# Transformer layer: two gated FFNs, three attention branches, gated merge

A Trainium2 kernel in raw Bass, and a series of changes to it. Each change is traced through the code, then its result is given.

The kernel streams 128-row weight units through two `raw` slots; ACT copies each into one of four `w_hi` slots (`split_hi`), DVE writes the remainder into `w_lo` (`split_lo`), and PE forms each product from three hi/lo matmuls in `ps`. Each FFN runs 11 groups of two tiles: PE does `gate_up` for one group and then `down` for the group before it, while ACT applies Silu and DVE forms the gated tiles and adds the down products into `xT` in `add_down`. Norms split across three engines: ACT squares, DVE sums the squares, PE sums over partitions, and ACT applies Ln and Exp. Between the FFNs come projections, stick-breaking, dilated and memory attention, and a gated merge. All order between engines is by hand-counted semaphores such as `hi_done`, `split_done`, `unit_done`, `sq_done`, `acc_done` and `down_added`.

## The inputs

The reference program's inputs, by name, type and shape:

~~~text
x: float32 [1, 1024, 1024]
mem: float32 [1, 256, 1024]
rel_bias: float32 [32, 6]
ffn1_norm: float32 [1, 1024]
ffn1_w_gu: float32 [1, 1024, 5632]
ffn1_w_down: float32 [1, 2816, 1024]
mix_norm: float32 [1, 1024]
mem_norm: float32 [1, 1024]
w_in: float32 [1, 1024, 5632]
w_mem_kv: float32 [1, 1024, 512]
dil_q_gain: float32 [1, 64]
dil_k_gain: float32 [1, 64]
x_q_gain: float32 [1, 64]
x_k_gain: float32 [1, 64]
w_br_sb: float32 [1, 384, 1024]
w_br_dil: float32 [1, 128, 1024]
w_br_x: float32 [1, 256, 1024]
w_out: float32 [1, 1024, 1024]
ffn2_norm: float32 [1, 1024]
ffn2_w_gu: float32 [1, 1024, 5632]
ffn2_w_down: float32 [1, 2816, 1024]
~~~

## The kernel

This version passes the check below. Parts that the changes do not touch are left out, as marked.

~~~python
from contextlib import ExitStack
import numpy as np
import concourse.bass as bass
from concourse import mybir
P = 128
D = 1024
S = 1024
DT = D // P
FF = 2816
FT = FF // P
MEM = 256
MB = MEM // P
HD = 64
HS, HDL, HX = 6, 6, 4
NG = 3
EPS = 1e-6
NEG = -1e30
GT = 2
NGRP = FT // GT
NRAW, NW = 2, 4
AHEAD = 2
BODY = 6 * GT
U_MEM = 0
U_FFN1 = U_MEM + 4
FFN_UNITS = 3 * FT
U_SB = U_FFN1 + FFN_UNITS
U_DIL = U_SB + 9
U_QX = U_DIL + 9
U_MERGE = U_QX + 2
U_OUT = U_MERGE + 4 * DT
U_FFN2 = U_OUT + DT
UNITS = U_FFN2 + FFN_UNITS
BR = (HS * HD + 2 * HD + HX * HD) // P
BR_OF = ((0, 3), (3, 4), (4, 6))
STRIP = 15 * P
G2_AT, G0_AT, G1_AT = 0, 8 * P, 10 * P
DIL = ((128, 1), (512, 4), (2048, 16))
TOE = 1152
F32 = mybir.dt.float32
F32R = mybir.dt.float32r
ALU = mybir.AluOpType
ACT = mybir.ActivationFunctionType
AX = mybir.AxisListType
PROJ = [("norm", MEM), ("norm", MEM), ("turn", MEM), ("turn", MEM)]
PROJ += [("copy", S), ("copy", S), ("turn", S)] * 3
PROJ += [("norm", S)] * 6 + [("turn", S)] * 3 + [("norm", S)] * 2
PR_SB, PR_DIL, PR_QX = 4, 13, 22
def count_before(kinds, n):
    return sum(k in kinds for k, _ in PROJ[:n])
def bank_pieces(lo, hi):
    return [(a, b) for a, b in ((lo, min(hi, 512)), (max(lo, 512), hi)) if a < b]
def layer(nc, x, mem, weights, gains, head_gains, rel_bias, consts, onehot, out):
    ctx = ExitStack()
    with ctx:
        base = -(-nc.sbuf_base // 64) * 64
        def at(name, off, shape, dt=F32):
            return nc.alloc_sbuf_tensor_at(name, shape, dt, offset=base + off)
        def sem(name):
            return ctx.enter_context(nc.semaphore(name))
        K = 1024
        XT = 0
        HH, HL = 32 * K, 64 * K
        RAW = 96 * K
        WH, WL = RAW + 4 * K * NRAW, RAW + 4 * K * (NRAW + NW)
        MISC = WL + 4 * K * NW
        AR = MISC + 10 * K
# ... lines 67 to 137 left out
        ps = ctx.enter_context(nc.psum_tensor("ps", [P, 4, 1024], F32))
        x_keep = nc.dram_tensor("x_keep", (P, DT * S), F32, kind="Internal").ap()
        toe_keep = nc.dram_tensor("toe_keep", (2, P, NG * TOE), F32, kind="Internal").ap()
# ... lines 141 to 172 left out
        y_turned, y_ready, y_out = sem("y_turned"), [sem("y_ready0"), sem("y_ready1")], [sem("y_out0"), sem("y_out1")]
        def after(eng, s, value):
            if not isinstance(value, int) or value > 0:
                eng.wait_ge(s, value)
        def at_turn(k, i, step=BODY):
            return k if i is None else step * i + k
        def o_tile(i):
            return o_sb[:, i, :] if i < 3 else o_dil[:, :] if i == 3 else o_x[:, i - 4, :]
        def merged_tile(m):
            return merged[:, m, :] if m < 6 else merged2[:, m - 6, :]
        def v_dil(g):
            return d_v[:, g] if g < 2 else d_v2
        def proj_dest(n):
            if n < 2:
                return mkT[:, n, :]
            if n < 4:
                return mv[:, :, (n - 2) * P:(n - 1) * P]
            if n < PR_DIL:
                return (sb_q[:, :], sb_k[:, :], sb_v[:, :, :])[(n - 4) % 3]
            if n < PR_DIL + 6:
                return d_qk[:, n - PR_DIL, :]
            if n < PR_QX:
                return v_dil(n - PR_DIL - 6)[:, :, :]
            return x_q[:, n - PR_QX, :]
        def proj_gain(n):
            return 3 if n < 2 else 0 if n < PR_DIL + 3 else 1 if n < PR_QX else 2
        def sum_count(s):
            head, i = divmod(s, 8)
            return head * 13 + (1 + 2 * i if i < 7 else 13)
        def ps_flat(lo, hi):
            return ps[:, 0:2, :].rearrange("p a b -> p (a b)")[:, lo:hi]
        def d_chunks(n):
            return sum(-(-len(dilated_plan(i % 8)[1]) // 4) for i in range(n))
# ... lines 206 to 243 left out
        @block.scalar
        def _(act):
            def split_hi(k, i=None):
                if i is None and k >= UNITS:
                    return
                act.wait_ge(raw_in[k % NRAW], 16 * (at_turn(k // NRAW, i, BODY // NRAW) + 1))
                after(act, unit_done, at_turn(k, i) - NW + 1)
                nc.scalar.activation(w_hi[:, k % NW].rearrange("p a b -> p (a b)"), raw[:, k % NRAW, :],
                                     ACT.Copy).then_inc(hi_done, 1)
            def square(r, k):
                sq, acc, rB, hf = norm_bufs[r // 2]
                if k > 2:
                    act.wait_ge(acc_done, 7 * r + k - 2)
                nc.scalar.activation(sq[:, k % 2, :] if k else acc[:], xT[:, k, :], ACT.Square).then_inc(sq_done, 1)
            def norm(r):
                sq, acc, rB, hf = norm_bufs[r // 2]
                act.wait_ge(ss_done, r + 1)
                nc.scalar.activation(rB[:], ps[:, 0, :], ACT.Ln, bias=eps_d[:, 0:1]).then_inc(ln_done, 1)
                act.wait_ge(ln_done, r + 1)
                nc.scalar.activation(rB[:], rB[:], ACT.Exp, scale=-0.5).then_inc(rstd_done, 1)
                for k in range(DT):
                    act.wait_ge(hf_done, 8 * r + k + 1)
                    nc.scalar.activation(h_hi[:, k, :], hf[:, k % 2, :], ACT.Copy).then_inc(h_hi_done, 1)
            def ffn_tile(k, t, i=None):
                split_hi(k + AHEAD, i)
                act.wait_ge(unit_done, at_turn(k, i) + 1)
                after(act, glu_done, at_turn(t, i, 2 * GT) - 1)
                nc.scalar.activation(silu[:, t % 2, :], ps[:, 0, :], ACT.Silu).then_inc(silu_done, 1)
                split_hi(k + 1 + AHEAD, i)
            def ffn(f, u0):
                t0, u1 = FT * f, u0 + 2 * GT
                for q in range(GT):
                    ffn_tile(u0 + 2 * q, t0 + q)
                with act.Fori(0, (NGRP - 1) // 2) as i:
                    for half in range(2):
                        k = u1 + 3 * GT * half
                        for q in range(GT):
                            ffn_tile(k + 2 * q, t0 + GT * (1 + half) + q, i)
                        for q in range(GT):
                            split_hi(k + 2 * GT + q + AHEAD, i)
                for q in range(GT):
                    split_hi(u0 + FFN_UNITS - GT + q + AHEAD)
            def proj(n, u):
                split_hi(u + AHEAD)
                kind, w = PROJ[n]
                if kind == "norm":
                    i = count_before(("norm",), n)
                    act.wait_ge(pr_copied, n + 1)
                    if i:
                        act.wait_ge(pr_aux, count_before(("norm", "turn"), n))
                    nc.scalar.activation(pr_sq[:, 0:w], proj_dest(n), ACT.Square).then_inc(pr_sq_done, 1)
            def proj_aux(n):
                kind, w = PROJ[n]
                if kind == "norm":
                    i, a = count_before(("norm",), n), count_before(("norm", "turn"), n)
                    act.wait_ge(pr_aux, a + 1)
                    after(act, pr_final, a)
                    nc.scalar.activation(pr_rs[:, 0:w], ps[:, 3, 0:w], ACT.Ln, bias=eps_h[:, 0:1]).then_inc(pr_ln, 1)
                    act.wait_ge(pr_ln, i + 1)
                    nc.scalar.activation(pr_rs[:, 0:w], pr_rs[:, 0:w], ACT.Exp, scale=-0.5).then_inc(pr_rstd, 1)
            def projections(n0, n1, u0):
                for n in range(n0, n1):
                    proj(n, u0 + n - n0)
                    if n > n0:
                        proj_aux(n - 1)
                proj_aux(n1 - 1)
            act.wait_ge(mem_in, 16)
            for b in range(MB):
                if b:
                    act.wait_ge(m_ss_done, b)
                nc.scalar.activation(m_sq[:], m_nat[:, b, :], ACT.Square, accum_out=m_ss[:, b:b + 1]).then_inc(m_ss_done, 1)
            act.wait_ge(m_ss_done, MB)
            act.wait_ge(consts_ready, 2)
            nc.scalar.activation(m_rs[:], m_ss[:], ACT.Ln, bias=eps_d[:, 0:1]).then_inc(m_rs_done, 1)
            act.wait_ge(m_rs_done, 1)
            nc.scalar.activation(m_rs[:], m_rs[:], ACT.Exp, scale=-0.5).then_inc(m_rs_done, 1)
            act.wait_ge(toe_kept, NG + 1)
            for hh in range(2):
                act.dma_start(toe_keep[hh:hh + 1, :, :], toe[hh:hh + 1, :].unsqueeze(1).to_broadcast([1, P, NG * TOE])
                              ).then_inc(toe_out, 16)
            for k in range(DT):
                act.wait_ge(mT_done, k + 1)
                nc.scalar.activation(mT_hi[:, k, :], mT[:, k, :], ACT.Copy).then_inc(mT_hi_done, 1)
            split_hi(0)
            split_hi(1)
            projections(0, 4, U_MEM)
            act.wait_ge(xT_done, 8)
            for k in range(DT):
                square(0, k)
            norm(0)
            ffn(0, U_FFN1)
            for k in range(DT):
                act.wait_ge(down_added, DT * (NGRP - 1) + k + 1)
                square(1, k)
            norm(1)
            act.wait_ge(h_ready, 16)
            act.dma_start(x_keep[:, :], xT[:, :, :].rearrange("p k s -> p (k s)")).then_inc(x_kept, 16)
            def sb_explog(s):
                a = (7 - s % 8) * P
                act.wait_ge(sb_z, s + 1)
                after(act, sb_sp_ready, s - 1)
                nc.scalar.activation(sb_l[:, s % 2, a:], ps[:, s % 2, a:], ACT.Abs).then_inc(sb_abs, 1)
                act.wait_ge(sb_abs, s + 1)
                nc.scalar.activation(sb_l[:, s % 2, a:], sb_l[:, s % 2, a:], ACT.Exp, scale=-1.0).then_inc(sb_exp, 1)
                act.wait_ge(sb_exp, s + 1)
                nc.scalar.activation(sb_l[:, s % 2, a:], sb_l[:, s % 2, a:], ACT.Ln, bias=1.0).then_inc(sb_ln, 1)
            def sb_weights(s):
                a = (7 - s % 8) * P
                act.wait_ge(sb_cum, s + 1)
                after(act, sb_av, s - 1)
                nc.scalar.activation(sb_a[:, s % 2, a:], ps[:, s % 2, a:], ACT.Exp).then_inc(sb_a_ready, 1)
            for pair in range(3):
# ... lines 356 to 369 left out
            for n in range(16):
# ... lines 371 to 378 left out
                for c in range(-(-len(blocks) // 4)):
                    w = min(4, len(blocks) - 4 * c) * P
                    act.wait_ge(d_turned, chunks + 1)
                    after(act, d_pv, chunks - 1)
                    nc.scalar.activation(d_pT[:, chunks % 2, 0:w], ps[:, 2, (chunks % 2) * 512:(chunks % 2) * 512 + w],
                                         ACT.Copy).then_inc(d_pT_ready, 1)
# ... lines 385 to 397 left out
            for m in range(DT):
                u = U_MERGE + 4 * m
                for b in range(3):
                    split_hi(u + b + AHEAD)
                    act.wait_ge(unit_done, u + b + 1)
                    if b:
                        after(act, gated_sum, 2 * (m - 1) + b)
                    else:
                        after(act, gated, 3 * (m - 1) + 1)
                    nc.scalar.activation(gate[:, b, :], ps[:, b, :], ACT.Sigmoid).then_inc(gate_done, 1)
                split_hi(u + 3 + AHEAD)
            act.wait_ge(gated_sum, 16)
            act.dma_start(x_back[:, :, :].rearrange("p k s -> p (k s)"), x_keep[:, :]).then_inc(x_back_in, 16)
            for m in range(DT):
                nc.scalar.activation(h_hi[:, m, :], merged_tile(m), ACT.Copy).then_inc(mg_hi_done, 1)
            for m in range(DT):
                split_hi(U_OUT + m + AHEAD)
                act.wait_ge(x_added, m + 1)
                square(2, m)
            norm(2)
            ffn(1, U_FFN2)
            for b in range(0, 8, 2):
                act.wait_ge(y_turned, b + 1)
                after(act, y_out[0], 16 * (b // 2))
                nc.scalar.activation(y_nat[:, 0, :], ps[:, 0, :], ACT.Copy).then_inc(y_ready[0], 1)
        def d_out(dve, n):
            hh, b = divmod(n, 8)
            dve.wait_ge(d_pv, d_chunks(n + 1))
            nc.vector.tensor_copy(o_dil[hh * HD:hh * HD + HD, b * P:(b + 1) * P],
                                  ps[hh * HD:hh * HD + HD, 3, (n % 2) * 512:(n % 2) * 512 + P]).then_inc(d_o, 1)
        @block.vector
        def _(dve):
            def split_lo(k, i=None):
                if i is None and k >= UNITS:
                    return
                dve.wait_ge(hi_done, at_turn(k, i) + 1)
                nc.vector.tensor_tensor(w_lo[:, k % NW].rearrange("p a b -> p (a b)"), raw[:, k % NRAW, :],
                                        w_hi[:, k % NW].rearrange("p a b -> p (a b)").bitcast(F32),
                                        ALU.subtract).then_inc(split_done, 1)
            def square_sum(r, k):
                sq, acc, rB, hf = norm_bufs[r // 2]
                dve.wait_ge(sq_done, 8 * r + k + 1)
                if k > 1:
                    dve.wait_ge(acc_done, 7 * r + k - 1)
                nc.vector.tensor_tensor(acc[:], acc[:], sq[:, k % 2, :], ALU.add).then_inc(acc_done, 1)
            def norm_rest(r, gain):
                sq, acc, rB, hf = norm_bufs[r // 2]
                dve.wait_ge(rstd_done, r + 1)
                for k in range(DT + 1):
                    if k < DT:
                        if k > 1:
                            dve.wait_ge(h_ready, 8 * r + k - 1)
                        nc.vector.scalar_tensor_tensor(out=hf[:, k % 2, :], in0=xT[:, k, :], scalar=g32[:, gain, k:k + 1],
                                                       in1=rB[:], op0=ALU.mult, op1=ALU.mult).then_inc(hf_done, 1)
                    if k:
                        dve.wait_ge(h_hi_done, 8 * r + k)
                        nc.vector.tensor_tensor(h_lo[:, k - 1, :], hf[:, (k - 1) % 2, :],
                                                h_hi[:, k - 1, :].bitcast(F32), ALU.subtract).then_inc(h_ready, 1)
            def glu_tile(k, t, slot, i=None):
                split_lo(k - 1 + AHEAD, i)
                split_lo(k + AHEAD, i)
                count = at_turn(t, i, 2 * GT)
                dve.wait_ge(unit_done, at_turn(k, i) + 1)
                dve.wait_ge(silu_done, count + 1)
                after(dve, a_ready, count - 1)
                nc.vector.scalar_tensor_tensor(out=glu[:, t % 2, :], in0=silu[:, t % 2, :], scalar=0.5, in1=ps[:, 1, :],
                                               op0=ALU.mult, op1=ALU.mult).then_inc(glu_done, 1)
                dve.wait_ge(glu_done, count + 1)
                nc.vector.tensor_copy(a_hi[:, slot, :], glu[:, t % 2, :]).then_inc(a_hi_done, 1)
                dve.wait_ge(a_hi_done, count + 1)
                nc.vector.tensor_tensor(a_lo[:, slot, :], glu[:, t % 2, :], a_hi[:, slot, :].bitcast(F32),
                                        ALU.subtract).then_inc(a_ready, 1)
            def add_down(g, k, i=None, finish=None):
                for m in range(DT):
                    if m < DT - 1:
                        dve.wait_ge(down_done, at_turn((DT - 1) * g + m + 1, i, 2 * (DT - 1)))
                    else:
                        dve.wait_ge(unit_done, at_turn(k + 1, i))
                    nc.vector.tensor_tensor(xT[:, m, :], xT[:, m, :], ps[:, 2 + m % 2, :], ALU.add).then_inc(down_added, 1)
                    if finish:
                        finish(m)
            def ffn(f, u0, finish=None):
                t0, g0, u1 = FT * f, NGRP * f, u0 + 2 * GT
                for q in range(GT):
                    glu_tile(u0 + 2 * q + 1, t0 + q, q)
                with dve.Fori(0, (NGRP - 1) // 2) as i:
                    for half in range(2):
                        k = u1 + 3 * GT * half
                        for q in range(GT):
                            glu_tile(k + 2 * q + 1, t0 + GT * (1 + half) + q, GT * (1 - half) + q, i)
                        for q in range(GT):
                            split_lo(k + 2 * GT + q + AHEAD, i)
                        add_down(g0 + half, k + 3 * GT - 1, i)
                for q in range(GT):
                    split_lo(u0 + FFN_UNITS - GT + q + AHEAD)
                add_down(g0 + NGRP - 1, u0 + FFN_UNITS - 1, None, finish)
            def proj(n, u):
                split_lo(u + AHEAD)
                kind, w = PROJ[n]
                dve.wait_ge(unit_done, u + 1)
                if kind == "turn":
                    after(dve, pr_aux, count_before(("norm", "turn"), n))
                    nc.vector.tensor_copy(pr_vT[:, 0:w], ps[:, n % 2, 0:w]).then_inc(pr_copied, 1)
                elif kind == "copy" and (n - PR_SB) % 3 == 0:
                    nc.vector.tensor_scalar(proj_dest(n), ps[:, n % 2, :], HD ** -0.5, None, ALU.mult).then_inc(pr_copied, 1)
                else:
                    nc.vector.tensor_copy(proj_dest(n), ps[:, n % 2, 0:w]).then_inc(pr_copied, 1)
            def proj_aux(n):
                kind, w = PROJ[n]
                i, a = count_before(("norm",), n), count_before(("norm", "turn"), n)
                if kind == "norm":
                    dve.wait_ge(pr_rstd, i + 1)
                    c = proj_gain(n)
                    nc.vector.scalar_tensor_tensor(out=proj_dest(n), in0=proj_dest(n), scalar=hg[:, c:c + 1],
                                                   in1=pr_rs[:, 0:w], op0=ALU.mult, op1=ALU.mult).then_inc(pr_final, 1)
                elif kind == "turn":
                    dve.wait_ge(pr_aux, a + 1)
                    nc.vector.tensor_copy(proj_dest(n), ps[:, 2, 0:w].rearrange("p (b c) -> p b c", c=P)).then_inc(pr_final, 1)
            def projections(n0, n1, u0):
                for n in range(n0, n1):
                    proj(n, u0 + n - n0)
                    if n > n0:
                        proj_aux(n - 1)
                proj_aux(n1 - 1)
# ... lines 522 to 544 left out
            for k in range(DT):
                dve.wait_ge(mT_hi_done, k + 1)
                nc.vector.tensor_tensor(mT_lo[:, k, :], mT[:, k, :], mT_hi[:, k, :].bitcast(F32),
                                        ALU.subtract).then_inc(mT_split, 1)
            split_lo(0)
            split_lo(1)
            projections(0, 4, U_MEM)
            for b in range(8):
                dve.wait_ge(x_turned, b + 1)
                nc.vector.tensor_copy(xT[:, :, b * P:(b + 1) * P], ps[:, b % 2, :].rearrange("p (k s) -> p k s", s=P)
                                      ).then_inc(xT_done, 1)
            for k in range(1, DT):
                square_sum(0, k)
            norm_rest(0, 0)
            dve.wait_ge(toe_out, 32)
            ffn(0, U_FFN1, lambda m: square_sum(1, m - 1) if m > 1 else None)
            square_sum(1, DT - 1)
            norm_rest(1, 1)
            def sb_softplus(s):
                a = (7 - s % 8) * P
                dve.wait_ge(sb_ln, s + 1)
                if s >= 2:
                    dve.wait_ge(sb_cum, s - 1)
                    dve.wait_ge(sb_sum_ready, sum_count(s - 2))
                nc.vector.scalar_tensor_tensor(out=sb_sp[:, s % 2, a:], in0=ps[:, s % 2, a:], scalar=0.0,
                                               in1=sb_l[:, s % 2, a:], op0=ALU.max, op1=ALU.add).then_inc(sb_soft, 1)
                dve.wait_ge(sb_soft, s + 1)
                nc.vector.tensor_tensor(sb_sp[:, s % 2, a:a + P], sb_sp[:, s % 2, a:a + P], causal,
                                        ALU.mult).then_inc(sb_sp_ready, 1)
            def sb_out(head):
                r = (head % 2) * HD
                dve.wait_ge(sb_av, 8 * head + 8)
                nc.vector.tensor_copy(o_sb[r:r + HD, head // 2, :], ps[r:r + HD, 2, :]).then_inc(sb_o, 1)
# ... lines 578 to 590 left out
            for n in range(16):
# ... lines 592 to 599 left out
                if len(segs) == 1:
                    nc.vector.tensor_tensor_reduce(d_p[:, n % 2, lo:hi], ps_flat(lo, hi), bias[:, hh, lo:hi], 1.0, -3e38,
                                                   ALU.add, ALU.max, b_max[:, 0:1]).then_inc(d_biased, 1)
                else:
                    for c, d in segs:
                        nc.vector.tensor_tensor(d_p[:, n % 2, c:d], ps_flat(c, d), bias[:, hh, c:d], ALU.add).then_inc(d_gap, 1)
                    nc.vector.memset(d_p[:, n % 2, segs[0][1]:segs[1][0]], NEG).then_inc(d_gap, 1)
                    gap_done += 3
                    dve.wait_ge(d_gap, gap_done)
                    nc.vector.tensor_reduce(b_max[:, 0:1], d_p[:, n % 2, lo:hi], AX.X, ALU.max).then_inc(d_biased, 1)
                dve.wait_ge(d_biased, n + 1)
                nc.vector.tensor_scalar(b_nmax[:], b_max[:], -1.0, None, ALU.mult).then_inc(d_negmax, 1)
                dve.wait_ge(d_exp, n + 1)
                after(dve, d_prob, n)
                nc.vector.reciprocal(b_rden[:], b_den[:]).then_inc(d_rden, 1)
                dve.wait_ge(d_rden, n + 1)
# ... lines 616 to 621 left out
            for n in range(8):
# ... lines 623 to 625 left out
                dve.wait_ge(xa_z, n + 1)
                after(dve, xa_prob, n)
                nc.vector.tensor_reduce(x_max[:], z, AX.X, ALU.max).then_inc(xa_max, 1)
                dve.wait_ge(xa_max, n + 1)
                if n:
# ... lines 631 to 647 left out
            for m in range(DT):
                u = U_MERGE + 4 * m
                for q in range(4):
                    split_lo(u + q + AHEAD)
                for b in range(3):
                    pair = (3, 0, 1)[b]
                    dve.wait_ge(gate_done, 3 * m + b + 1)
                    if b < 2:
                        dve.wait_ge(br_done, 2 * m + b + 1)
                    else:
                        dve.wait_ge(unit_done, u + 4)
                    to = merged_tile(m) if b == 0 else gate[:, b, :]
                    nc.vector.tensor_tensor(to, gate[:, b, :], ps[:, pair, :], ALU.mult).then_inc(gated, 1)
                for b in range(1, 3):
# ... lines 662 to 666 left out
                dve.wait_ge(mg_hi_done, m + 1)
                nc.vector.tensor_tensor(h_lo[:, m, :], merged_tile(m), h_hi[:, m, :].bitcast(F32),
                                        ALU.subtract).then_inc(mg_split, 1)
            dve.wait_ge(x_back_in, 16)
            dve.wait_ge(mg_split, DT)
            for m in range(DT):
                split_lo(U_OUT + m + AHEAD)
                dve.wait_ge(unit_done, U_OUT + m + 1)
                nc.vector.tensor_tensor(xT[:, m, :], x_back[:, m, :], ps[:, 2 + m % 2, :], ALU.add).then_inc(x_added, 1)
                if m > 1:
                    square_sum(2, m - 1)
            square_sum(2, DT - 1)
            norm_rest(2, 2)
            ffn(1, U_FFN2)
            for b in range(1, 8, 2):
                dve.wait_ge(y_turned, b + 1)
                after(dve, y_out[1], 16 * (b // 2))
                nc.vector.tensor_copy(y_nat[:, 1, :], ps[:, 1, :]).then_inc(y_ready[1], 1)
        @block.tensor
        def _(pe):
            def mm(o, a, b, start, stop):
                return pe.matmul(o, a, b, start=start, stop=stop, skip_group_check=True)
            def product(pair, slot, hi, lo, width, tiles=DT, w0=0, there=None):
                halves = [(c, min(c + 512, width)) for c in range(0, width, 512)]
                for k in range(tiles):
                    if there:
                        there(k)
                    first, final = k == 0, k == tiles - 1
                    for c, d in halves:
                        mm(ps[:, pair, c:d], w_hi[:, slot, w0 + k, :], hi(k)[:, c:d], first, False)
                        mm(ps[:, pair, c:d], w_hi[:, slot, w0 + k, :], lo(k)[:, c:d], False, False)
                    for c, d in halves:
                        last = mm(ps[:, pair, c:d], w_lo[:, slot, w0 + k, :], hi(k)[:, c:d], False, final)
                return last
            def hh(k):
                return h_hi[:, k, :]
            def hl(k):
                return h_lo[:, k, :]
            def gate_up(k, t, i=None, there=None):
                for part in range(2):
                    pe.wait_ge(split_done, at_turn(k, i) + part + 1)
                    after(pe, (silu_done, glu_done)[part], at_turn(t, i, 2 * GT))
                    product(part, (k + part) % NW, hh, hl, S, there=there if part == 0 else None).then_inc(unit_done, 1)
            def down(g, k, slot, i=None):
                pe.wait_ge(split_done, at_turn(k, i) + GT)
                pe.wait_ge(a_ready, at_turn(GT * g, i, 2 * GT) + GT)
                for m in range(DT):
                    pair = 2 + m % 2
                    if m >= 2 or i is None:
                        pe.wait_ge(down_added, at_turn(DT * g, i, 2 * DT) + m - 1)
                    for q in range(GT):
                        s = (k + q) % NW
                        for c in (0, 512):
                            mm(ps[:, pair, c:c + 512], w_hi[:, s, m, :], a_hi[:, slot + q, c:c + 512], q == 0, False)
                            mm(ps[:, pair, c:c + 512], w_hi[:, s, m, :], a_lo[:, slot + q, c:c + 512], False, False)
                        for c in (0, 512):
                            last = mm(ps[:, pair, c:c + 512], w_lo[:, s, m, :], a_hi[:, slot + q, c:c + 512], False, q == GT - 1)
                    if m < DT - 1:
                        last.then_inc(down_done, 1)
                    else:
                        last.then_inc(unit_done, GT)
            def ffn(f, u0, r):
                t0, g0, u1 = FT * f, NGRP * f, u0 + 2 * GT
                gate_up(u0, t0, there=lambda k: pe.wait_ge(h_ready, 8 * r + k + 1))
                for q in range(1, GT):
                    gate_up(u0 + 2 * q, t0 + q)
                with pe.Fori(0, (NGRP - 1) // 2) as i:
                    for half in range(2):
                        k = u1 + 3 * GT * half
                        for q in range(GT):
                            gate_up(k + 2 * q, t0 + GT * (1 + half) + q, i)
                        down(g0 + half, k + 2 * GT, GT * half, i)
                down(g0 + NGRP - 1, u0 + FFN_UNITS - GT, 0)
            def norm_sum(r):
                acc = norm_bufs[r // 2][1]
                pe.wait_ge(acc_done, 7 * r + 7)
                for c in (0, 512):
                    last = mm(ps[:, 0, c:c + 512], ones, acc[:, c:c + 512], True, True)
                last.then_inc(ss_done, 1)
            def proj(n, u, hi, lo, there=None):
                kind, w = PROJ[n]
                pe.wait_ge(split_done, u + 1)
                if n >= 2:
                    pe.wait_ge(pr_copied, n - 1)
                product(n % 2, u % NW, hi, lo, w, there=there).then_inc(unit_done, 1)
            def proj_aux(n):
                kind, w = PROJ[n]
                i, a = count_before(("norm",), n), count_before(("norm", "turn"), n)
                if kind == "norm":
                    pe.wait_ge(pr_sq_done, i + 1)
                    after(pe, pr_final, a)
                    for c in range(0, w, 512):
                        d = min(w, c + 512)
                        last = mm(ps[:, 3, c:d], head_ones, pr_sq[:, c:d], True, True)
                    last.then_inc(pr_aux, 1)
                elif kind == "turn":
                    pe.wait_ge(pr_copied, n + 1)
                    after(pe, pr_final, a)
                    for b in range(w // P):
                        last = pe.transpose(ps[:, 2, b * P:(b + 1) * P], pr_vT[:, b * P:(b + 1) * P], ident)
                    last.then_inc(pr_aux, 1)
            def projections(n0, n1, u0, hi, lo, there=None):
                for n in range(n0, n1):
                    proj(n, u0 + n - n0, hi, lo, there if n == n0 else None)
                    if n > n0:
                        proj_aux(n - 1)
                proj_aux(n1 - 1)
# ... lines 774 to 791 left out
            pe.wait_ge(mT_done, DT)
            projections(0, 4, U_MEM, lambda k: mT_hi[:, k, :], lambda k: mT_lo[:, k, :],
                        there=lambda k: pe.wait_ge(mT_split, k + 1))
            pe.wait_ge(pr_copied, 4)
            pe.wait_ge(pr_final, 4)
            for b in range(8):
                pe.wait_ge(x_in[b], 16)
                if b >= 2:
                    pe.wait_ge(xT_done, b - 1)
                for k in range(DT):
                    last = pe.transpose(ps[:, b % 2, k * P:(k + 1) * P], x_nat[:, b, k * P:(k + 1) * P], ident)
                last.then_inc(x_turned, 1)
            norm_sum(0)
            ffn(0, U_FFN1, 0)
            norm_sum(1)
            def sb_scores(s):
                head, j = s // 8, 7 - s % 8
                r = (head % 2) * HD
                after(pe, sb_a_ready, s - 1)
                for c, d in bank_pieces(j * P, S):
                    last = mm(ps[:, s % 2, c:d], sb_k[r:r + HD, j * P:(j + 1) * P], sb_q[r:r + HD, c:d], True, False)
                last.then_inc(sb_z, 1)
            def sb_cumulate(s):
                j = 7 - s % 8
                pe.wait_ge(sb_sp_ready, s + 1)
                if j < 7:
                    pe.wait_ge(sb_sum_ready, sum_count(s - 1))
                for c, d in bank_pieces(j * P, S):
                    mm(ps[:, s % 2, c:d], neg_tri, sb_sp[:, s % 2, c:d], False, False)
                for c, d in bank_pieces((j + 1) * P, S):
                    mm(ps[:, s % 2, c:d], neg_ones, sb_sum[:, s % 2, c:d], False, False)
                mm(ps[:, s % 2, j * P:(j + 1) * P], ident, neg_mask, False, True).then_inc(sb_cum, 1)
            def sb_values(s):
                head, j = s // 8, 7 - s % 8
                r = (head % 2) * HD
                pe.wait_ge(sb_a_ready, s + 1)
                if j == 7:
                    after(pe, sb_o, head)
                for c, d in bank_pieces(j * P, S):
                    last = mm(ps[r:r + HD, 2, c:d], sb_v[:, j, r:r + HD], sb_a[:, s % 2, c:d], j == 7 or (j == 3 and c < 512), j == 0)
                last.then_inc(sb_av, 1)
            for pair in range(3):
                there = (lambda k: pe.wait_ge(h_ready, 8 + k + 1)) if pair == 0 else None
                after(pe, sb_o, 2 * pair)
                projections(PR_SB + 3 * pair, PR_SB + 3 * pair + 3, U_SB + 3 * pair, hh, hl, there)
                pe.wait_ge(pr_copied, PR_SB + 3 * pair + 3)
                pe.wait_ge(pr_final, count_before(("norm", "turn"), PR_SB + 3 * pair + 3))
                s0 = 16 * pair
                sb_scores(s0)
# ... lines 841 to 848 left out
            projections(PR_DIL, PR_QX, U_DIL, hh, hl)
            pe.wait_ge(pr_copied, PR_QX)
            pe.wait_ge(pr_final, count_before(("norm", "turn"), PR_QX))
            def d_scores(n):
                head, b = divmod(n, 8)
# ... lines 854 to 895 left out
            projections(PR_QX, PR_QX + 2, U_QX, hh, hl)
            pe.wait_ge(pr_copied, PR_QX + 2)
            pe.wait_ge(pr_final, count_before(("norm", "turn"), PR_QX + 2))
            for n in range(8):
                h, half = divmod(n, 2)
# ... lines 901 to 918 left out
            for m in range(DT):
                u = U_MERGE + 4 * m
                for b in range(3):
# ... lines 922 to 924 left out
                    if m and b == 2:
                        pe.wait_ge(gate_done, 3 * m)
                    product(b, (u + b) % NW, hh, hl, S).then_inc(unit_done, 1)
                pe.wait_ge(split_done, u + 4)
                if m == 0:
                    pe.wait_ge(o_split, BR)
                for b in range(3):
# ... lines 932 to 936 left out
                    product((3, 0, 1)[b], (u + 3) % NW, lambda k: oM_hi[:, k0 + k, :], lambda k: oM_lo[:, k0 + k, :], S,
                            tiles=k1 - k0, w0=k0).then_inc(br_done if b < 2 else unit_done, 1)
            for m in range(DT):
                u = U_OUT + m
                pe.wait_ge(split_done, u + 1)
                if m >= 2:
                    pe.wait_ge(x_added, m - 1)
                product(2 + m % 2, u % NW, hh, hl, S, there=(lambda k: pe.wait_ge(mg_split, k + 1)) if m == 0 else None
                        ).then_inc(unit_done, 1)
            norm_sum(2)
            ffn(1, U_FFN2, 2)
            pe.wait_ge(down_added, 16 * NGRP)
            for b in range(8):
                after(pe, y_ready[b % 2], b // 2)
# ... lines 951 to 953 left out
def dilated_plan(b):
    g2 = [((7 - b + k) * P, 2, k) for k in range(b + 1)]
    g0 = [(G0_AT + (k - b + 1) * P, 0, k) for k in range(max(b - 1, 0), b + 1)]
    g1 = [(G1_AT + i * P, 1, b - i) for i in range(min(b, 4) + 1)]
    end = G1_AT + (min(b, 4) + 1) * P
    segs = [((7 - b) * P, end)] if b else [(7 * P, 8 * P), (9 * P, end)]
    return segs, g2 + g0 + g1
def dilated_windows():
    back = TOE - 1 - P
    return ([(2, G2_AT, 8 * P, back - 7 * P), (0, G0_AT, 2 * P, back - P)]
            + [(1, G1_AT + i * P, P, back - i * P) for i in range(5)])
def t5_bucket(dist):
    exact, last, farthest = 16, 31, 2048
    if dist < exact:
        return dist
    f = np.float32
    large = exact + int(f(np.log(f(dist) / f(exact))) / f(np.log(farthest / exact)) * f(exact))
    return min(large, last)
def bias_onehot():
    t = np.zeros((33, NG, TOE), np.float32)
    for g, (w, d) in enumerate(DIL):
        for x in range(TOE):
            dist = S - 1 - x
            ok = 0 <= dist <= w and dist % d == 0
            t[t5_bucket(dist) if ok else 32, g, x] = 1.0
    return t.reshape(33, NG * TOE)
def constants():
    i, j = np.arange(P)[:, None], np.arange(P)[None, :]
    one = np.ones((P, P))
    tiles = [i == j, -1.0 * (i >= j), -one, one, i // HD == j // HD, i < j, NEG * (i >= j)]
    return np.ascontiguousarray(np.stack([np.asarray(t, np.float32) for t in tiles], axis=1))
def column_units(w, tiles):
    n = w.shape[0] // P
    return [w[:, c * P:(c + 1) * P].reshape(n, P, P).transpose(1, 0, 2).reshape(P, n * P) for c in tiles]
def swiglu_units(w_gu, w_down):
    def gu(g):
        return column_units(w_gu, [c for t in range(GT * g, GT * g + GT) for c in (t, FT + t)])
    def down(g):
        return [w_down[f * P:(f + 1) * P] for f in range(GT * g, GT * g + GT)]
    units = gu(0)
    for g in range(1, NGRP):
        units += gu(g) + down(g - 1)
    return units + down(NGRP - 1)
def weight_units(w_mem_kv, f1_gu, f1_down, w_in, w_br, w_out, f2_gu, f2_down):
    units = column_units(w_mem_kv, range(4)) + swiglu_units(f1_gu, f1_down)
    units += column_units(w_in, [q + 3 * i for q in range(3) for i in range(3)])
    units += column_units(w_in, range(9, 20))
    for m in range(DT):
        units += column_units(w_in, [20 + b * DT + m for b in range(3)])
        units += [np.pad(column_units(w_br, [m])[0], ((0, 0), (0, (DT - BR) * P)))]
    units += column_units(w_out, range(DT)) + swiglu_units(f2_gu, f2_down)
    return np.ascontiguousarray(np.stack(units))
_ORDER = ["x", "mem", "weights", "gains", "head_gains", "rel_bias", "consts", "onehot"]
def kernel(**inputs):
# ... lines 1008 to 1011 left out
    arrays = {
# ... lines 1013 to 1017 left out
        "head_gains": np.stack([np.tile(a[n][0], 2) for n in ("dil_q_gain", "dil_k_gain", "x_q_gain", "x_k_gain")], axis=1),
# ... lines 1019 to 1024 left out
    args = [nc.dram_tensor(f"in_{n}", arrays[f"in_{n}"].shape, F32, kind="ExternalInput").ap() for n in _ORDER]
    out = nc.dram_tensor("out_0", (S, D), F32, kind="ExternalOutput").ap()
# ... lines 1027 to 1030 left out
~~~

## The check

Each version is built for the chip and then run in the instruction-level simulator with its race detector on. The run must end, and the outputs must be finite and agree with the reference within bounds. A version can fail by a data race (a PSUM bank conflict among them), a semaphore race, a deadlock, NaN or inf, wrong values, a read of memory that it has not written, or a refusal by the build. The simulator fills memory that was never written with NaN and refuses most reads of bytes that still belong to an earlier tile.

## Change 1, to the kernel above

~~~diff
--- before.py
+++ after.py
@@ -673,9 +673,8 @@
                 split_lo(U_OUT + m + AHEAD)
                 dve.wait_ge(unit_done, U_OUT + m + 1)
                 nc.vector.tensor_tensor(xT[:, m, :], x_back[:, m, :], ps[:, 2 + m % 2, :], ALU.add).then_inc(x_added, 1)
-                if m > 1:
-                    square_sum(2, m - 1)
-            square_sum(2, DT - 1)
+                if m:
+                    square_sum(2, m)
             norm_rest(2, 2)
             ffn(1, U_FFN2)
             for b in range(1, 8, 2):
@@ -712,8 +711,7 @@
                 pe.wait_ge(a_ready, at_turn(GT * g, i, 2 * GT) + GT)
                 for m in range(DT):
                     pair = 2 + m % 2
-                    if m >= 2 or i is None:
-                        pe.wait_ge(down_added, at_turn(DT * g, i, 2 * DT) + m - 1)
+                    after(pe, down_added, at_turn(DT * g, i, 2 * DT) + max(m - 1, 0))
                     for q in range(GT):
                         s = (k + q) % NW
                         for c in (0, 512):
~~~

The change calls `square_sum(2, m)` in the same pass that adds tile m, instead of one pass later, and makes `down` wait on `down_added` at every m, floored at the previous groups' total. Two things are to be checked: whether `square_sum(2, m)` can wait on `sq_done` there without blocking what ACT needs to issue that square, and whether `down` can reach every `down_added` count it waits for.

ACT issues `square(2, m)` after `split_hi(U_OUT + m + AHEAD)`, after `act.wait_ge(x_added, m + 1)` and, for m above 2, after `acc_done` reaches 14 + m - 2. In pass m DVE first runs `split_lo(U_OUT + m + AHEAD)`, which waits on `hi_done` from that very `split_hi`, so ACT is already past it. The add then raises `x_added` to m + 1, and `square_sum(2, m - 2)` left `acc_done` at 14 + m - 2 two passes earlier. ACT therefore needs nothing that lies behind the `sq_done` wait. Calls for m of 1 to 7 bring `acc_done` to 21, the count `norm_sum(2)` waits for.

For group G, `down` now waits for 8G + max(m - 1, 0). PE has issued all eight products of group G - 1 before it starts `down` for G, so `add_down` can finish its eight adds and reach 8G. For m of 2 and up the extra m - 1 adds take tiles 0 to m - 2, whose products are already issued. Group 0 waits for 0 at m of 0 and 1. The second FFN starts at 88, which is 11 groups of 8.

Verdict: it passes the check.

Result: the version passed the check.

## Change 2, to the kernel above

~~~diff
--- before.py
+++ after.py
@@ -332,6 +332,7 @@
                 square(0, k)
             norm(0)
             ffn(0, U_FFN1)
+            act.preload_act_table_set("natural_log_exp_and_others")
             for k in range(DT):
                 act.wait_ge(down_added, DT * (NGRP - 1) + k + 1)
                 square(1, k)
@@ -410,6 +411,7 @@
             act.dma_start(x_back[:, :, :].rearrange("p k s -> p (k s)"), x_keep[:, :]).then_inc(x_back_in, 16)
             for m in range(DT):
                 nc.scalar.activation(h_hi[:, m, :], merged_tile(m), ACT.Copy).then_inc(mg_hi_done, 1)
+            act.preload_act_table_set("natural_log_exp_and_others")
             for m in range(DT):
                 split_hi(U_OUT + m + AHEAD)
                 act.wait_ge(x_added, m + 1)
@@ -469,6 +471,8 @@
                                         ALU.subtract).then_inc(a_ready, 1)
             def add_down(g, k, i=None, finish=None):
                 for m in range(DT):
+                    if m in (2, 4):
+                        split_lo(k + m // 2 - 2 + AHEAD, i)
                     if m < DT - 1:
                         dve.wait_ge(down_done, at_turn((DT - 1) * g + m + 1, i, 2 * (DT - 1)))
                     else:
~~~

The change adds two `preload_act_table_set` calls on ACT, and `split_lo` calls at m of 2 and 4 in `add_down`. Two things are to be checked: whether each weight unit is split by `split_lo` exactly once, so that `split_done` counts the units ready in `w_lo`, and whether every activation that follows a preload finds its function in the table set then active.

In the loop `add_down` receives k + 3 * GT - 1, that is k + 5, so its new calls at m of 2 and 4 split units k + 6 and k + 7. The loop just above still runs `split_lo(k + 2 * GT + q + AHEAD, i)`, which for q of 0 and 1 names the same two units. Each half therefore makes 8 splits for 6 units.

The preloads stand before Square, Ln and Exp. The Trainium skill's page "ScalarE: Activation LUTs" puts exp and ln in this set and says that the compiler places a load before any activation needing another, so this place holds.

In the first half k is 8. The first `split_lo(14)` reads `raw` slot 0 and counts unit 14 on `split_done`; the slot's next unit is 16, its ninth fill. The second `split_lo(14)` waits only for `hi_done` of 15, behind which `split_hi(14)` saw the eighth fill. Nothing orders that read before the ninth fill's write. The surplus `split_done` count, which would release PE early, arises only after this read, so the unordered read comes first.

Verdict: it fails with a data race.

Result: the version failed with a data race.

~~~text
RaceCondition: Single-core race (core 0)
READ(raw_52) without proper synchronization with prior op WRITE(raw_52) that updates raw_in0 to 144, but this READ only waited on raw_in0 >= 128. The prior op is SDMA packets on HWDGE queue of SP (qSPDynamicHW) engines 0,1,2,3,4,5,6,7,8,9,10,11,12,13,14,15 (#30 on engine 0).
Prior Instruction I-156 :  SP DMACopy out=[dt.float32@raw_52_set:[[2048, 128], [1, 1024]], R64[SP_bcreg0_lo:SP_bcreg0_hi]] in=[dt.float32@in_weights_set:R[SP_tmp_154][[1024, 128], [1, 1024]], R64[SP_bcreg0_lo:SP_bcreg0_hi]] queue=qSPDynamicHW mode=Copy oob_is_err=True cce_op=AluOpType.bypass single_packet=False ant_dge_precooked=True  update:S[raw_in0]+=16
[cut]
~~~

## Change 3, to the kernel above

~~~diff
--- before.py
+++ after.py
@@ -506,6 +506,7 @@
                 kind, w = PROJ[n]
                 i, a = count_before(("norm",), n), count_before(("norm", "turn"), n)
                 if kind == "norm":
+                    dve.wait_ge(pr_copied, n + 1)
                     dve.wait_ge(pr_rstd, i + 1)
                     c = proj_gain(n)
                     nc.vector.scalar_tensor_tensor(out=proj_dest(n), in0=proj_dest(n), scalar=hg[:, c:c + 1],
@@ -557,8 +558,7 @@
                 square_sum(0, k)
             norm_rest(0, 0)
             dve.wait_ge(toe_out, 32)
-            ffn(0, U_FFN1, lambda m: square_sum(1, m - 1) if m > 1 else None)
-            square_sum(1, DT - 1)
+            ffn(0, U_FFN1, lambda m: square_sum(1, m) if m else None)
             norm_rest(1, 1)
             def sb_softplus(s):
                 a = (7 - s % 8) * P
@@ -712,8 +712,7 @@
                 pe.wait_ge(a_ready, at_turn(GT * g, i, 2 * GT) + GT)
                 for m in range(DT):
                     pair = 2 + m % 2
-                    if m >= 2 or i is None:
-                        pe.wait_ge(down_added, at_turn(DT * g, i, 2 * DT) + m - 1)
+                    after(pe, down_added, at_turn(DT * g, i, 2 * DT) + max(m - 1, 0))
                     for q in range(GT):
                         s = (k + q) % NW
                         for c in (0, 512):
~~~

The change adds a `pr_copied` wait to the vector `proj_aux`, runs `square_sum(1, m)` right after tile m's add, and has `down` wait on `down_added` at every m. Two things are to be checked: whether ACT can issue the square behind each `sq_done` wait while `add_down` is held there, and whether each `down_added` count is reachable and covers the last read of the `ps` pair being written.

After tile m's add in the last `add_down` of the first FFN, `down_added` stands at 80 + m + 1, and `square_sum(1, m)` waits for `sq_done` of 8 + m + 1. ACT's `square(1, m)` waits for that same 81 + m and, for m above 2, for `acc_done` of 7 + m - 2, left by `square_sum(1, m - 2)`. ACT has also left `ffn(0, U_FFN1)`: DVE's two `split_lo` calls before this `add_down` waited on `hi_done` from ACT's last two `split_hi`. Each square can issue, and m of 1 to 7 bring `acc_done` to the 14 that `norm_sum(1)` needs.

`down` for group G waits for 8G at m of 0 and 1. PE has issued all of group G - 1's products by then, so its eight adds can complete, tiles 6 and 7 among them, within an FFN the last readers of pairs 2 and 3; no wait is weaker than the one it replaces. At m of 2 and up, 8G + m - 1 includes add m - 2, the last reader of pair `2 + m % 2`, whose product is already issued.

The `pr_copied` wait for n + 1 follows DVE's own `proj(n)`, which raises it.

Verdict: it passes the check.

Result: the version passed the check.

## Change 4, to the kernel above

~~~diff
--- before.py
+++ after.py
@@ -307,6 +307,7 @@
                     if n > n0:
                         proj_aux(n - 1)
                 proj_aux(n1 - 1)
+            act.preload_act_table_set("natural_log_exp_and_others")
             act.wait_ge(mem_in, 16)
             for b in range(MB):
                 if b:
@@ -332,6 +333,7 @@
                 square(0, k)
             norm(0)
             ffn(0, U_FFN1)
+            act.preload_act_table_set("natural_log_exp_and_others")
             for k in range(DT):
                 act.wait_ge(down_added, DT * (NGRP - 1) + k + 1)
                 square(1, k)
@@ -410,6 +412,7 @@
             act.dma_start(x_back[:, :, :].rearrange("p k s -> p (k s)"), x_keep[:, :]).then_inc(x_back_in, 16)
             for m in range(DT):
                 nc.scalar.activation(h_hi[:, m, :], merged_tile(m), ACT.Copy).then_inc(mg_hi_done, 1)
+            act.preload_act_table_set("natural_log_exp_and_others")
             for m in range(DT):
                 split_hi(U_OUT + m + AHEAD)
                 act.wait_ge(x_added, m + 1)
@@ -469,6 +472,8 @@
                                         ALU.subtract).then_inc(a_ready, 1)
             def add_down(g, k, i=None, finish=None):
                 for m in range(DT):
+                    if m in (2, 4):
+                        split_lo(k + m // 2 - 2 + AHEAD, i)
                     if m < DT - 1:
                         dve.wait_ge(down_done, at_turn((DT - 1) * g + m + 1, i, 2 * (DT - 1)))
                     else:
@@ -485,11 +490,7 @@
                         k = u1 + 3 * GT * half
                         for q in range(GT):
                             glu_tile(k + 2 * q + 1, t0 + GT * (1 + half) + q, GT * (1 - half) + q, i)
-                        for q in range(GT):
-                            split_lo(k + 2 * GT + q + AHEAD, i)
                         add_down(g0 + half, k + 3 * GT - 1, i)
-                for q in range(GT):
-                    split_lo(u0 + FFN_UNITS - GT + q + AHEAD)
                 add_down(g0 + NGRP - 1, u0 + FFN_UNITS - 1, None, finish)
             def proj(n, u):
                 split_lo(u + AHEAD)
@@ -712,8 +713,7 @@
                 pe.wait_ge(a_ready, at_turn(GT * g, i, 2 * GT) + GT)
                 for m in range(DT):
                     pair = 2 + m % 2
-                    if m >= 2 or i is None:
-                        pe.wait_ge(down_added, at_turn(DT * g, i, 2 * DT) + m - 1)
+                    after(pe, down_added, at_turn(DT * g, i, 2 * DT) + max(m - 1, 0))
                     for q in range(GT):
                         s = (k + q) % NW
                         for c in (0, 512):
~~~

The change preloads an activation table set at three places, moves the down phase's `split_lo` calls into `add_down`, and has `down` wait on `down_added` at every m. Two things are to be checked: whether the moved `split_lo` calls cover the same units once each without PE or ACT needing them earlier, and whether every `down_added` count in `down` is reached before `add_down` needs that product.

`add_down` gets k + 5 in the loop, so its calls at m of 2 and 4 split k + 6 and k + 7, the units of the removed lines. The tail gets u0 + 65 and splits u0 + 66 and u0 + 67, again as before. `down` needs `split_done` of k + 6, and the two `glu_tile` calls already split k + 2 to k + 5; units k + 6 and k + 7 feed the next `gate_up`, or after the last turn the tail's `down`, which PE reaches after this `down`. ACT's `split_hi` of those two needs `unit_done` of k + 3 and k + 4, reached by `gate_up`, so `hi_done` does not hang on `down`. ACT's next, `split_hi(k + 8)`, waits for `unit_done` of k + 5, which the end of `down` supplies anyway. Each unit is split once and in time.

`down` for group G waits for 8G, then 8G + m - 1. From PE the first needs group G - 1's products, issued earlier; the second needs adds 0 to m - 2, whose products precede product m.

The preloads choose only a starting set: per the Trainium skill's "ScalarE: Activation LUTs", the compiler loads a set before each activation needing one.

Verdict: it passes the check.

Result: the version passed the check.

## Change 5, to the kernel above

~~~diff
--- before.py
+++ after.py
@@ -712,8 +712,7 @@
                 pe.wait_ge(a_ready, at_turn(GT * g, i, 2 * GT) + GT)
                 for m in range(DT):
                     pair = 2 + m % 2
-                    if m >= 2 or i is None:
-                        pe.wait_ge(down_added, at_turn(DT * g, i, 2 * DT) + m - 1)
+                    after(pe, down_added, at_turn(DT * g, i, 2 * DT) + max(m - 1, 0))
                     for q in range(GT):
                         s = (k + q) % NW
                         for c in (0, 512):
~~~

The change makes `down` wait on `down_added` at every m, inside and outside the loop, with m of 0 and 1 both waiting for the previous groups' total. Two things are to be checked: whether `add_down` can reach each count without first needing the product that `down` is holding back, and whether each count covers the add that last read the `ps` pair being written.

PE runs `gate_up` for group G + 1 and then `down` for group G, and DVE runs the matching `glu_tile` calls and then `add_down` for G. With `at_turn(DT * g, i, 2 * DT)` the base is 8G in every turn. At m of 0 and 1 `down` waits for 8G, the total of groups 0 to G - 1. Those adds need seven `down_done` counts per group and the `unit_done` raise at m of 7, all attached to products that PE issued before this `down`. At m of 2 and up it waits for m - 1 adds of its own group, tiles 0 to m - 2, whose products are ahead of product m. Group 0 starts at 0; the first FFN's tail starts at 80, from ten groups in five turns; the second FFN begins at 88. Every count is reachable.

Product m writes pair `2 + m % 2`. For m of 2 and up that pair was last read by add m - 2, the add that brings the count to 8G + m - 1. For m of 0 and 1 the readers within an FFN were tiles 6 and 7 of group G - 1, both inside 8G; no wait is weaker than the one it replaces, so what was read before an FFN's first group stays fenced as before. No product overwrites an unread sum.

Verdict: it passes the check.

Result: the version passed the check.

## Change 6, on top of change 1

~~~diff
--- before.py
+++ after.py
@@ -250,13 +250,16 @@
                 after(act, unit_done, at_turn(k, i) - NW + 1)
                 nc.scalar.activation(w_hi[:, k % NW].rearrange("p a b -> p (a b)"), raw[:, k % NRAW, :],
                                      ACT.Copy).then_inc(hi_done, 1)
-            def square(r, k):
+            def norm(r, x_there):
                 sq, acc, rB, hf = norm_bufs[r // 2]
-                if k > 2:
-                    act.wait_ge(acc_done, 7 * r + k - 2)
-                nc.scalar.activation(sq[:, k % 2, :] if k else acc[:], xT[:, k, :], ACT.Square).then_inc(sq_done, 1)
-            def norm(r):
-                sq, acc, rB, hf = norm_bufs[r // 2]
+                for k in range(DT):
+                    x_there(k)
+                    if k == 0:
+                        nc.scalar.activation(acc[:], xT[:, 0, :], ACT.Square).then_inc(sq_done, 1)
+                    else:
+                        if k > 2:
+                            act.wait_ge(acc_done, 7 * r + k - 2)
+                        nc.scalar.activation(sq[:, k % 2, :], xT[:, k, :], ACT.Square).then_inc(sq_done, 1)
                 act.wait_ge(ss_done, r + 1)
                 nc.scalar.activation(rB[:], ps[:, 0, :], ACT.Ln, bias=eps_d[:, 0:1]).then_inc(ln_done, 1)
                 act.wait_ge(ln_done, r + 1)
@@ -288,10 +291,10 @@
                 kind, w = PROJ[n]
                 if kind == "norm":
                     i = count_before(("norm",), n)
-                    act.wait_ge(pr_copied, n + 1)
+                    act.wait_ge(unit_done, u + 1)
                     if i:
                         act.wait_ge(pr_aux, count_before(("norm", "turn"), n))
-                    nc.scalar.activation(pr_sq[:, 0:w], proj_dest(n), ACT.Square).then_inc(pr_sq_done, 1)
+                    nc.scalar.activation(pr_sq[:, 0:w], ps[:, n % 2, 0:w], ACT.Square).then_inc(pr_sq_done, 1)
             def proj_aux(n):
                 kind, w = PROJ[n]
                 if kind == "norm":
@@ -327,15 +330,9 @@
             split_hi(0)
             split_hi(1)
             projections(0, 4, U_MEM)
-            act.wait_ge(xT_done, 8)
-            for k in range(DT):
-                square(0, k)
-            norm(0)
+            norm(0, lambda k: act.wait_ge(xT_done, 8))
             ffn(0, U_FFN1)
-            for k in range(DT):
-                act.wait_ge(down_added, DT * (NGRP - 1) + k + 1)
-                square(1, k)
-            norm(1)
+            norm(1, lambda k: act.wait_ge(down_added, 8 * (NGRP - 1) + k + 1))
             act.wait_ge(h_ready, 16)
             act.dma_start(x_keep[:, :], xT[:, :, :].rearrange("p k s -> p (k s)")).then_inc(x_kept, 16)
             def sb_explog(s):
@@ -412,9 +409,7 @@
                 nc.scalar.activation(h_hi[:, m, :], merged_tile(m), ACT.Copy).then_inc(mg_hi_done, 1)
             for m in range(DT):
                 split_hi(U_OUT + m + AHEAD)
-                act.wait_ge(x_added, m + 1)
-                square(2, m)
-            norm(2)
+            norm(2, lambda k: act.wait_ge(x_added, k + 1))
             ffn(1, U_FFN2)
             for b in range(0, 8, 2):
                 act.wait_ge(y_turned, b + 1)
@@ -506,6 +501,7 @@
                 kind, w = PROJ[n]
                 i, a = count_before(("norm",), n), count_before(("norm", "turn"), n)
                 if kind == "norm":
+                    dve.wait_ge(pr_copied, n + 1)
                     dve.wait_ge(pr_rstd, i + 1)
                     c = proj_gain(n)
                     nc.vector.scalar_tensor_tensor(out=proj_dest(n), in0=proj_dest(n), scalar=hg[:, c:c + 1],
@@ -557,8 +553,7 @@
                 square_sum(0, k)
             norm_rest(0, 0)
             dve.wait_ge(toe_out, 32)
-            ffn(0, U_FFN1, lambda m: square_sum(1, m - 1) if m > 1 else None)
-            square_sum(1, DT - 1)
+            ffn(0, U_FFN1, lambda m: square_sum(1, m) if m else None)
             norm_rest(1, 1)
             def sb_softplus(s):
                 a = (7 - s % 8) * P
@@ -711,7 +706,7 @@
                 pe.wait_ge(a_ready, at_turn(GT * g, i, 2 * GT) + GT)
                 for m in range(DT):
                     pair = 2 + m % 2
-                    after(pe, down_added, at_turn(DT * g, i, 2 * DT) + max(m - 1, 0))
+                    after(pe, down_added, at_turn(DT * g, i, 2 * DT) + m - 1)
                     for q in range(GT):
                         s = (k + q) % NW
                         for c in (0, 512):
@@ -746,6 +741,8 @@
                 pe.wait_ge(split_done, u + 1)
                 if n >= 2:
                     pe.wait_ge(pr_copied, n - 1)
+                    if PROJ[n - 2][0] == "norm":
+                        pe.wait_ge(pr_sq_done, count_before(("norm",), n - 1))
                 product(n % 2, u % NW, hi, lo, w, there=there).then_inc(unit_done, 1)
             def proj_aux(n):
                 kind, w = PROJ[n]
~~~

The change folds the squares into `norm`, squares projections directly from `ps`, pairs `square_sum(1, m)` with tile m, and alters several waits, including `down`'s. Two things are to be checked: whether both readers of `ps[:, n % 2]` finish before `product` rewrites it, and whether all `split_hi` calls ahead of `norm(2, ...)` can complete while `square_sum(2, m)` waits on `sq_done`.

PE's `product` for n waits for `pr_copied` of n - 1 and, when entry n - 2 is a norm, for `pr_sq_done` of the norms up to it. Both the DVE copy and the ACT square of the old `ps[:, n % 2]` are finished before the rewrite, so this order holds.

At `norm(2, ...)` ACT must pass all eight `split_hi` first. At m of 6, `split_hi(U_OUT + 8)` waits for `unit_done` of U_OUT + 5; PE's unit U_OUT + 4 waits for `split_done` of U_OUT + 5; DVE, stopped in `square_sum(2, 1)`, has reached U_OUT + 4 and waits for `sq_done` of 18, which ACT raises only after those calls. That circle is closed.

An earlier fault stands at projection 0. ACT's Square and DVE's `tensor_copy` both read `ps[:, 0, 0:256]`, and each waits only for `unit_done` of 1; neither waits for the other. The Trainium skill's "PSUM — Partial Sum Buffer" counts two engines' reads of one bank and quadrant at once as a collision. This meets the first weight unit, long before `norm(2, ...)`.

Verdict: it fails with a data race.

Result: the version failed with a data race.

~~~text
PsumBankConflict: PSUM bank conflict (core 0): DVE READ(ps) and the earlier Activation READ(ps) both use PSUM bank 0, partitions 0-31, and nothing orders them: the earlier instruction is Activation instruction #18 and engine DVE is only synchronized with Activation instructions through #17. Two engines may not access one 2048-byte PSUM bank within the same 32-partition quadrant at the same time, reads included and whether or not their bytes overlap (here partitions 0-127 on Activation and 0-127 on DVE): the bank is one single-ported RAM per partition and the hardware does not arbitrate. On trn2 the NEFF runs to completion and NRT reports TRAINIUM_NC_ERROR_TYPE_PSUM_COLLISION (NRT_EXEC_COMPLETED_WITH_ERR, code 1004), a colliding read can return corrupted data and a colliding Activation or DVE write is mostly dropped; measured for every pairing of a PE write, an Activation read or write and a DVE read or write in one block, clean across quadrants and across banks. Order the two with a semaphore wait, or put them on different banks. (neuron-cc's scheduler fences such pairs, in a pass concourse does not run; Tile serializes the accesses to each PSUM bank.)
[cut]
~~~
